# A change to a kernel

A Trainium2 kernel in raw Bass. Each change is traced through the code before it is run; then its result is given, and at the end why.

## The inputs

From the reference program:

~~~python
D_MODEL = 1024
BATCH = 1
SEQ = 1024
DEPTH = 2
DEC_BATCH = 8
DEC_SEQ = 16
PAST_LEN = 128
CHUNK = 64
Q_BLOCK = 128
N_MIXERS = 2
N_MLA = (DEPTH + 1) // 2
N_SB = DEPTH // 2
MLA_HEADS = 8
MLA_NOPE = 128
MLA_ROPE = 64
MLA_V = 128
MLA_Q_LORA = 512
MLA_KV_LORA = 256
MLA_IN = MLA_Q_LORA + MLA_KV_LORA + MLA_ROPE
ROPE_THETA = 10000.0
SB_HEADS = 16
SB_HEAD_DIM = 64
SB_WIDTH = SB_HEADS * SB_HEAD_DIM
D_FF = 4 * D_MODEL
EPS = 1e-6
kernel_name = 'hybrid_mla_stickbreaking_streaming_step'
_drawn_inputs = setup_inputs
def setup_inputs(seed: int = 0) -> dict:
    key = jax.random.key(seed)
    ks = jax.random.split(key, 24)
    f32 = jnp.float32
    def w(k, shape, fan_in):
        return jax.random.normal(k, shape, f32) * (fan_in ** -0.5)
    def gain(k, shape):
        return 1.0 + 0.1 * jax.random.normal(k, shape, f32)
    return {
        'x_prompt': jax.random.normal(ks[0], (BATCH, SEQ, D_MODEL), f32),
        'x_sample': jax.random.normal(ks[1], (DEC_BATCH, DEC_SEQ, D_MODEL), f32),
        'cache_mla_ckv': jax.random.normal(ks[2], (N_MLA, DEC_BATCH, PAST_LEN, MLA_KV_LORA), f32),
        'cache_mla_krope': jax.random.normal(ks[3], (N_MLA, DEC_BATCH, PAST_LEN, MLA_ROPE), f32),
        'cache_sb_k': jax.random.normal(ks[4], (N_SB, DEC_BATCH, PAST_LEN, SB_HEADS, SB_HEAD_DIM), f32),
        'cache_sb_v': jax.random.normal(ks[5], (N_SB, DEC_BATCH, PAST_LEN, SB_HEADS, SB_HEAD_DIM), f32),
        'norm_mix': gain(ks[6], (DEPTH, D_MODEL)),
        'norm_mlp': gain(ks[7], (DEPTH, D_MODEL)),
        'norm_final': gain(ks[8], (D_MODEL,)),
        'mla_w_in': w(ks[9], (N_MLA, D_MODEL, MLA_IN), D_MODEL),
        'mla_g_q': gain(ks[10], (N_MLA, MLA_Q_LORA)),
        'mla_w_qb': w(ks[11], (N_MLA, MLA_Q_LORA, MLA_HEADS * (MLA_NOPE + MLA_ROPE)), MLA_Q_LORA),
        'mla_g_kv': gain(ks[12], (N_MLA, MLA_KV_LORA)),
        'mla_w_kvb': w(ks[13], (N_MLA, MLA_KV_LORA, MLA_HEADS * (MLA_NOPE + MLA_V)), MLA_KV_LORA),
        'mla_w_o': w(ks[14], (N_MLA, MLA_HEADS * MLA_V, D_MODEL), MLA_HEADS * MLA_V),
        'sb_w_in': w(ks[15], (N_SB, D_MODEL, 3 * SB_WIDTH), D_MODEL),
        'sb_w_o': w(ks[16], (N_SB, SB_WIDTH, D_MODEL), SB_WIDTH),
        'mlp_w_up': w(ks[17], (DEPTH, D_MODEL, D_FF), D_MODEL),
        'mlp_w_down': w(ks[18], (DEPTH, D_FF, D_MODEL), D_FF),
    }
def setup_inputs(seed=0):
    import zlib
    import numpy as np
    out = dict(_drawn_inputs(seed))
    spreads = {}
    factors = {'mla_g_q': 3.319}
    for name, (base, spread) in spreads.items():
        noise = np.random.default_rng([zlib.crc32(name.encode()), seed]).standard_normal(out[name].shape)
        drawn = base * np.exp(spread * noise) if base else spread * noise
        out[name] = __import__('jax').numpy.asarray(drawn.astype(out[name].dtype))
    for name, factor in factors.items():
        out[name] = (out[name] * factor).astype(out[name].dtype)
    return out
~~~

## The kernel

This version passes the check below. Parts that the changes do not touch are left out, as marked.

~~~python
from contextlib import ExitStack
import numpy as np
import concourse.bass as bass
from concourse import mybir
F32 = mybir.dt.float32
F32R = mybir.dt.float32r
BF16 = mybir.dt.bfloat16
ACT = mybir.ActivationFunctionType
ALU = mybir.AluOpType
AX = mybir.AxisListType
P = 128
D_MODEL = 1024
KT = D_MODEL // P
SEQ = 1024
DEC_BATCH, DEC_SEQ, PAST = 8, 16, 128
NPT = SEQ // P
NT = NPT + 1
TOK = NT * P
HEADS, NOPE, ROPE, VDIM = 8, 128, 64, 128
# ... lines 20 to 22 left out
SB_HEADS, SB_DIM = 16, 64
D_FF = 4 * D_MODEL
# ... lines 25 to 31 left out
GQ = 2 * P
# ... lines 33 to 44 left out
        self.sem, self.credit = nc.alloc_semaphore(name), credit
    def start(self, engine):
        engine.sem_inc(self.sem, self.credit)
    def wait(self, engine, count):
        engine.wait_ge(self.sem, count + self.credit)
def mla_input_stage(nc, io, scratch, raw):
    with nc.cleanup_on_exit(), ExitStack() as ctx:
        def sb(name, shape, dt=F32):
            return ctx.enter_context(nc.sbuf_tensor(name, shape, dt))
# ... lines 54 to 81 left out
        half = sb("a_half", [P, 1])
        bank = ctx.enter_context(nc.psum_tensor("a_ps", [P, 8, 512], F32))
# ... lines 84 to 90 left out
        ident = io["ident"]
# ... lines 92 to 101 left out
        def _(sp):
# ... lines 103 to 132 left out
            def store(t):
                sp.wait_ge(s["a_ckv"], t + 1)
                c_out = io["new_p_ckv"][0, 0, t * P:(t + 1) * P, :] if t < NPT else \
                    io["new_s_ckv"][0].rearrange("b s d -> (b s) d")
                sp.dma_start(c_out, ckv[t % 2][:]).then_inc(s[f"a_st{t % 2}"], 16)
                sp.wait_ge(s["a_kr"], t + 1)
                k_out = io["new_p_krope"][0, 0, t * P:(t + 1) * P, :] if t < NPT else \
                    io["new_s_krope"][0].rearrange("b s d -> (b s) d")
                sp.dma_start(k_out, kr[t % 2][:, 0:ROPE]).then_inc(s[f"a_st{t % 2}"], 16)
# ... lines 142 to 251 left out
        def _(dve):
# ... lines 253 to 264 left out
            def latents_lo(t):
                cols = slice(t * P, (t + 1) * P)
# ... lines 267 to 408 left out
def score_columns(q):
    used = (q + 1) * P
    keys = max(used, 2 * P)
# ... lines 412 to 424 left out
STEPS = 2 * NPT
T_TASKS = tasks_before(STEPS)
GROUPS = STEPS // 2
def raw_weights(nc, ctx):
    return [ctx.enter_context(nc.sbuf_tensor(f"raw_{n}", shape, F32)) for n, shape in (
# ... lines 430 to 436 left out
def mla_attention_stage(nc, io, scratch, raw):
    PAIRS = HEADS // 2
# ... lines 439 to 443 left out
    with nc.cleanup_on_exit(), ExitStack() as ctx:
        def sb(name, shape, dt=F32):
            return ctx.enter_context(nc.sbuf_tensor(name, shape, dt))
# ... lines 447 to 457 left out
        bank = ctx.enter_context(nc.psum_tensor("b_ps", [P, 8, 512], F32))
        score = [bank[:, 2 * u:2 * u + 2, :].rearrange("p b c -> p (b c)") for u in range(2)]
        cqT, ckvT, krT, ident = io["cqT"], io["ckvT"], io["krT"], io["ident"]
        def signal(name, credit=0):
            return Signal(nc, name, credit)
# ... lines 463 to 467 left out
        s_done = signal("b_s")
# ... lines 469 to 471 left out
        t_done, t_hi, t_lo = signal("b_t"), signal("b_t_hi"), signal("b_t_lo", 3)
        zero_done = signal("b_zero")
        pv_done, o_done = signal("b_pv", 2), signal("b_o", 1)
        o_out = [signal(f"b_o_out{u}", 16) for u in range(2)]
        def task_bank(m):
            return bank[:, 4 + m % 3, :]
# ... lines 478 to 485 left out
        def _(sp):
# ... lines 487 to 491 left out
            def store(i, g):
                o_done.wait(sp, i * GROUPS + g + 1)
                cols = slice((g % 4) * GQ, (g % 4 + 1) * GQ)
                sp.dma_start(scratch["oT"][2 * i + g // 4, :, cols], o_st[g % 2][:]).then_inc(
                    o_out[g % 2].sem, 16)
# ... lines 497 to 520 left out
        def _(act):
            exp_done.start(act)
            o_done.start(act)
            def project_hi(i, n):
                proj.wait(act, PROJ * i + n + 1)
                ps = project_bank(n)
# ... lines 527 to 589 left out
        def _(dve):
# ... lines 591 to 596 left out
            def project_lo(i, n):
# ... lines 598 to 600 left out
                ps = project_bank(n)
# ... lines 602 to 667 left out
        def _(pe):
            proj.start(pe)
            pv_done.start(pe)
            def project(i, n, first=False):
# ... lines 672 to 675 left out
                ps = project_bank(n)
# ... lines 677 to 694 left out
            def body(i, is_last):
                def scores(n):
# ... lines 697 to 700 left out
                    for at, width, key in chunks:
                        out = score[n % 2][:, at:at + width]
                        keys = slice(key, key + width)
# ... lines 704 to 720 left out
                def values(g):
# ... lines 722 to 757 left out
def mla_sample_stage(nc, io, scratch):
    assert (PAST + DEC_SEQ - 1) // CHUNK <= PAST // CHUNK
    with nc.cleanup_on_exit(), ExitStack() as ctx:
        def sb(name, shape, dt=F32):
            return ctx.enter_context(nc.sbuf_tensor(name, shape, dt))
        def signal(name, credit=0):
            return Signal(nc, name, credit)
# ... lines 765 to 778 left out
        bank = ctx.enter_context(nc.psum_tensor("c_ps", [P, 8, 512], F32))
        q_smp, ckvT, krT, ident = io["q_smp"], io["ckvT"], io["krT"], io["ident"]
# ... lines 781 to 785 left out
        s_done, nmax, nbias, exp_done = (signal(f"c_{n}") for n in ("s", "nm", "nb", "e"))
        recip, normed, t_done, t_out = (signal(f"c_{n}") for n in ("rc", "nd", "t", "to"))
        pv_done, lat_out, o_done, o_out, stored = (signal(f"c_{n}") for n in ("pv", "lo", "o", "oo", "st"))
        block = ctx.enter_context(nc.Block())
        @block.sync
        def _(sp):
            for j in range(4):
                cols = slice(2 * j * (NOPE + VDIM), 2 * (j + 1) * (NOPE + VDIM))
# ... lines 794 to 857 left out
        def _(dve):
# ... lines 859 to 861 left out
            def new_keys(b):
                cols = slice(SEQ + b * DEC_SEQ, SEQ + (b + 1) * DEC_SEQ)
# ... lines 864 to 888 left out
        def _(pe):
# ... lines 890 to 904 left out
            def keys(b):
# ... lines 906 to 928 left out
            def values(b):
# ... lines 930 to 963 left out
class NormToFeatures:
    def __init__(self, nc, ctx, name, x, gain, xn, junk, h_t, bank, ident):
        self.x, self.gain, self.xn, self.junk, self.h_t, self.bank = x, gain, xn, junk, h_t, bank
        self.ident = ident
        self.stat = ctx.enter_context(nc.sbuf_tensor(f"{name}_stat", [P, NT, 3], F32))
        self.half = ctx.enter_context(nc.sbuf_tensor(f"{name}_half", [P, 1], F32))
# ... lines 970 to 1016 left out
def tokens_split(nc, ctx, name):
    hi = ctx.enter_context(nc.sbuf_tensor(f"{name}_h", [P, KT, TOK], F32R))
    with nc.sbuf_tensor(f"{name}_raw", [P, KT, TOK], F32) as raw:
        pass
    return raw, (hi, ctx.enter_context(nc.sbuf_tensor(f"{name}_l", [P, KT, TOK], F32R)))
def output_and_mlp_stage(nc, io, scratch, layer, w_o, load_x, tokens, next_gain):
    final = layer == 1
    CH = 4
    CHUNKS = D_FF // (CH * P)
    GROUP = TOK // 3
# ... lines 1027 to 1031 left out
    with nc.cleanup_on_exit(), ExitStack() as ctx:
        name = f"m{layer}"
        def sb(n, shape, dt=F32, stack=ctx):
            return stack.enter_context(nc.sbuf_tensor(f"{name}_{n}", shape, dt))
        def signal(n, credit=0):
            return Signal(nc, f"{name}_{n}", credit)
# ... lines 1038 to 1061 left out
        bank = ctx.enter_context(nc.psum_tensor(f"{name}_ps", [P, 8, 512], F32))
# ... lines 1063 to 1080 left out
        def _(sp):
# ... lines 1082 to 1092 left out
            if load_x:
                rows = io["x_prompt"][0].rearrange("(t p) d -> p t d", p=P)
# ... lines 1095 to 1105 left out
            def body(c, last):
# ... lines 1107 to 1115 left out
                if final:
                    for t in range(NT):
                        norm_2.normed.wait(sp, t + 1)
                        rows = io["y_prompt"][0, t * P:(t + 1) * P, :] if t < NPT else \
# ... lines 1120 to 1125 left out
        def _(act):
            relu_done.start(act)
            def output_hi(t):
                g = [a <= t < b for a, b in O_PIECES].index(True)
                cols = slice(t * P, (t + 1) * P)
                o_in[g].wait(act, 16)
                act.copy(h_t[0][:, :, cols], o_raw[:, :, cols]).then_inc(o_hi.sem, 1)
            for k in range(KT):
                w_in[k].wait(act, 16)
                act.copy(w_o_t[k][1][0][:], w_o_t[k][0][:]).then_inc(w_hi.sem, 1)
# ... lines 1136 to 1146 left out
            def body(c, last):
                def up_split(j):
                    up_in.wait(act, 16 * (CH * c + j + 1))
                    up_done.wait(act, 3 * (CH * c + j) - 3)
                    act.copy(w_up[j % 2][0][:], up_raw[:]).then_inc(up_hi.sem, 1)
                up_split(0)
                up_split(1)
                for j in range(CH):
                    dn_in.wait(act, 16 * (CH * c + j + 1))
                    dn_done.wait(act, DOWN + DOWN * c)
                    act.copy(w_dn[j][0][:], dn_raw[:]).then_inc(dn_hi.sem, 1)
# ... lines 1158 to 1207 left out
        def _(dve):
# ... lines 1209 to 1211 left out
            def add(t, half, count):
                n = HALVES * t + half
                dn_done.wait(dve, count + n + 1)
                cols = slice(half * 512, (half + 1) * 512)
                dve.tensor_tensor(x[:, t, cols], bank[:, 4 + n % 3, :], x[:, t, cols], ALU.add).then_inc(
# ... lines 1217 to 1241 left out
            def body(c, last):
                for n in range(12):
                    j, g = n // 3, n % 3
                    cols = slice(g * GROUP, (g + 1) * GROUP)
# ... lines 1246 to 1265 left out
        def _(pe):
            up_done.start(pe)
            dn_done.start(pe)
            def down(t, half, w, weights, count, ready=None):
                n = HALVES * t + half
                added.wait(pe, count + n - 2)
# ... lines 1272 to 1278 left out
            for t in range(NT):
                o_lo.wait(pe, t + 1)
                for half in range(HALVES):
                    down(t, half, h_t, [w for _, w in w_o_t], 0,
                         (lambda k: w_lo[k % 2].wait(pe, k // 2 + 1)) if t == half == 0 else None)
# ... lines 1284 to 1311 left out
def sb_operands(nc, ctx, name):
    q = ctx.enter_context(nc.sbuf_tensor(f"{name}_q", [P, 2, SEQ], F32R))
    k = [ctx.enter_context(nc.sbuf_tensor(f"{name}_k{s}", [P, 2, SEQ], F32R)) for s in "hl"]
    return q, k, ctx.enter_context(nc.sbuf_tensor(f"{name}_v", [P, NPT, 2 * SB_DIM], F32))
QK_LOADS = 12
def load_queries_keys(sp, scratch, operands, p, done):
    q, k, _ = operands
    for a in range(2):
        dims = slice(a * SB_DIM, (a + 1) * SB_DIM)
        for s in range(2):
            rows = slice(s * SB_DIM, (s + 1) * SB_DIM)
            sp.dma_start(f32(q[rows, a, :]), scratch["sb_q"][bass.ds(p, 1), s, dims, 0:SEQ].rearrange(
                "o c t -> (o c) t")).then_inc(done, 16)
            for twice in range(2):
                rows = slice(twice * SB_DIM, (twice + 1) * SB_DIM)
                sp.dma_start(f32(k[s][rows, a, :]), scratch["sb_k"][bass.ds(p, 1), s, dims, :].rearrange(
                    "o c t -> (o c) t")).then_inc(done, 16)
def load_values(sp, io, operands, p, done):
    sp.dma_start(operands[2][:], io["new_p_sb_v"][0, 0].rearrange("(t p) h c -> p t (h c)", p=P)[
        :, :, bass.ds(p * 2 * SB_DIM, 2 * SB_DIM)]).then_inc(done, 16)
def sb_input_stage(nc, io, scratch, h_t, sample):
    WIDTH = 512
# ... lines 1334 to 1336 left out
    COLS = TOK // 3
    TASKS = []
# ... lines 1339 to 1356 left out
    def count(test, n, slot=None):
        return sum(test(m) for m in range(max(n, 0)) if slot is None or m % 3 == slot)
    def halves_stored(m):
        return to_halves(m) or turned(m)
    with nc.cleanup_on_exit(), ExitStack() as ctx:
        def sb(name, shape, dt=F32, stack=ctx):
            return stack.enter_context(nc.sbuf_tensor(name, shape, dt))
        def signal(name, credit=0):
            return Signal(nc, name, credit)
# ... lines 1366 to 1369 left out
        for u in range(2 * PIECES):
# ... lines 1371 to 1373 left out
            with nc.sbuf_tensor(f"d_w{u}raw", [P, 2, WIDTH], F32) as raw:
# ... lines 1375 to 1378 left out
        bank = ctx.enter_context(nc.psum_tensor("d_ps", [P, 8, 512], F32))
        w_in = [signal(f"d_w_in{u}") for u in range(2 * PIECES)]
        w_hi, w_lo = signal("d_w_hi"), [signal("d_wlo_dve"), signal("d_wlo_pool")]
        done, rows_out, smp_out = signal("d_done"), signal("d_rows_out"), signal("d_smp_out")
# ... lines 1383 to 1387 left out
        def task_bank(n):
            return bank[:, 4 + n % 4, :]
# ... lines 1390 to 1397 left out
        def _(sp):
# ... lines 1399 to 1404 left out
            def store_rows(n):
                kind, g, t = TASKS[n]
                cols = slice((g % 2) * WIDTH, (g % 2 + 1) * WIDTH)
                rows = io[f"new_{'s' if t == NPT else 'p'}_sb_{kind}"][0].rearrange("b s h c -> (b s) (h c)")
                at = 0 if t == NPT else t * P
                rows_out.wait(sp, count(to_rows, n + 1))
                sp.dma_start(rows[at:at + P, cols], rows_st[n % 3][:]).then_inc(rows_stored[n % 3].sem, 16)
# ... lines 1412 to 1425 left out
            for n in range(N):
# ... lines 1427 to 1429 left out
                if to_halves(n):
                    lo_out.wait(sp, count(to_halves, n + 1))
                    store_halves(n)
                if n >= 1 and turned(n - 1):
                    kt_lo.wait(sp, count(turned, n))
# ... lines 1435 to 1438 left out
                if n == PRELOAD_AT:
                    for u in range(3):
                        half_stored[u].wait(sp, 32 * count(halves_stored, LAST, u))
                        rows_stored[u].wait(sp, 16 * count(to_rows, LAST, u))
                    done.wait(sp, LAST)
                    load_queries_keys(sp, scratch, first_pair, 0, first_in.sem)
                    load_values(sp, io, first_pair, 0, first_in.sem)
            for u in range(3):
                rows_stored[u].wait(sp, 16 * count(to_rows, N, u))
                half_stored[u].wait(sp, 32 * count(halves_stored, N, u))
            first_in.wait(sp, 16 * (QK_LOADS + 1))
        @block.scalar
        def _(act):
            def weights_hi(piece):
                w_in[piece % (2 * PIECES)].wait(act, 16 * (piece // (2 * PIECES) + 1))
                raw, hi, _ = w[piece % (2 * PIECES)]
                act.copy(hi[:], raw[:]).then_inc(w_hi.sem, 1)
            def turned_hi(n):
# ... lines 1457 to 1464 left out
                half_stored[n % 3].wait(act, 32 * count(halves_stored, n, n % 3))
                act.copy(half_st[n % 3][0][:], turn_bank(m)).then_inc(kt_hi.sem, 1)
            for piece in range(PIECES):
                weights_hi(piece)
            for n in range(N):
# ... lines 1470 to 1474 left out
                if to_halves(n):
                    half_stored[n % 3].wait(act, 32 * count(halves_stored, n, n % 3))
                    act.copy(half_st[n % 3][0][:, 0:COLS], task_bank(n)[:, 0:COLS]).then_inc(hi_out.sem, 1)
                if to_sample(n):
                    act.copy(q_smp[:, PAIRS_W * g + t // 3, :], task_bank(n)[:, COLS - P:COLS]).then_inc(
                        smp_out.sem, 1)
                if to_rows(n):
                    rows_stored[n % 3].wait(act, 16 * count(to_rows, n, n % 3))
                    act.copy(rows_st[n % 3][:], task_bank(n)).then_inc(rows_out.sem, 1)
# ... lines 1484 to 1496 left out
        def _(dve):
            for piece in range(0, PIECES, 2):
                weights_rest(dve, piece)
            for n in range(N):
                kind, g, t = TASKS[n]
                hi, lo = (x[:, 0:COLS] for x in half_st[n % 3])
                if to_halves(n):
                    hi_out.wait(dve, count(to_halves, n + 1))
                    if to_sample(n):
                        smp_out.wait(dve, count(to_sample, n + 1))
                    dve.tensor_tensor(lo, task_bank(n)[:, 0:lo.shape[1]], f32(hi), ALU.subtract).then_inc(
                        lo_out.sem, 1)
                if n >= 1 and turned(n - 1):
                    hi, lo = half_st[(n - 1) % 3]
                    kt_hi.wait(dve, count(turned, n))
# ... lines 1512 to 1514 left out
        def _(pe):
            def turn(n):
                m = n - K_FIRST
                rows_out.wait(pe, count(to_rows, n + 1))
                if m >= 2:
                    if turned(n - 2):
                        kt_lo.wait(pe, count(turned, n - 1))
                    else:
                        kt_smp.wait(pe, TASKS[n - 2][1] - 1)
# ... lines 1524 to 1527 left out
            for n in range(N):
                kind, g, t = TASKS[n]
                if n >= 4:
                    if to_halves(n - 4):
                        lo_out.wait(pe, count(to_halves, n - 3))
                    else:
                        rows_out.wait(pe, count(to_rows, n - 3))
                for k in range(KT):
# ... lines 1536 to 1539 left out
                    if kind == "q":
                        at, cols = (t // 3) * P, slice((t % 3) * COLS, (t % 3 + 1) * COLS)
# ... lines 1542 to 1550 left out
class SbSchedule:
    PAIRS = SB_HEADS // 2
    PAIR_STEPS = 2 * NPT
    STEPS = 2 * PAIR_STEPS
    UNITS, GROUPS = STEPS // 2, STEPS // 4
# ... lines 1556 to 1559 left out
    SAMPLE_STEPS = 4
# ... lines 1561 to 1568 left out
    def chunks(cls, n):
        keys = max((cls.where(n)[2] + 1) * P, 2 * P)
# ... lines 1571 to 1586 left out
    def sample_task(cls, n):
# ... lines 1588 to 1590 left out
        return kind, f + cls.SAMPLE_STEPS * (n // cls.STEPS)
# ... lines 1592 to 1596 left out
    def before(cls, n):
# ... lines 1598 to 1602 left out
    def count(cls, m, *wanted):
        kinds = cls.kinds()
        bodies, rest = divmod(m, len(kinds))
        return bodies * sum(k in wanted for k in kinds) + sum(k in wanted for k in kinds[:rest])
# ... lines 1607 to 1610 left out
    def task_of(cls, kind, f):
        return cls.before(cls.step_of(kind, f) + 1) - 1
def sb_attention_stage(nc, io, scratch, first_pair, sample):
    S = SbSchedule
    BODIES = S.PAIRS // 2
    TASKS = S.before(S.STEPS)
    TURNS = [2 * 2 * NPT, 2 * NPT]
    HALF = S.PAIRS // 2
    ROWS = 2 * DEC_SEQ
    SMP = slice(SEQ, TOK)
    with nc.cleanup_on_exit(), ExitStack() as ctx:
        def sb(name, shape, dt=F32):
            return ctx.enter_context(nc.sbuf_tensor(name, shape, dt))
        def signal(name, credit=0):
            return Signal(nc, name, credit)
# ... lines 1626 to 1634 stand in the diff
        rest = [sb(f"e_r{u}", [P, SEQ + 1]) for u in range(2)]
        o_st = [sb(f"e_o{u}", [P, GQ]) for u in range(2)]
        zero = sb("e_zero", [P, 1])
        by_batch = [x[:].rearrange("p a (b q) -> p a b q", b=DEC_BATCH) for x in sample]
        q_mask = sb("e_qmask", [P, HALF, 2])
        q_z = [sb(f"e_qz{u}", [P, HALF, 2, DEC_SEQ]) for u in range(2)]
        keysT = [sb(f"e_kT{u}", [P, HALF, KEYS]) for u in range(2)]
        keep_s = sb("e_us", [P, KEYS])
# ... lines 1643 to 1648 stand in the diff
        qk_in, v_in = signal("e_qk_in"), signal("e_v_in")
        s_done = signal("e_s")
        kept, taken = signal("e_kept"), signal("e_taken")
        scanned, weighted = signal("e_scan", 4), signal("e_weighted", 2)
        t_done, t_out = signal("e_t", 4), [signal("e_t_act", 2), signal("e_t_dve", 2)]
# ... lines 1654 to 1662 stand in the diff
            used = (S.where(n)[2] + 1) * P
            c = S.chunks_before(n)
            return [(c + j, key, min(width, used - key), bank[:, (c + j) % 4, 0:width])
                    for j, (key, width) in enumerate(S.chunks(n))]
        def take(n):
            q, c = S.where(n)[2], S.chunks_before(n) % S.TAKE
            first = c * 512 + (P if q == 4 else 0)
            return take_ring[:, first:first + (q + 1) * P]
        def slot(m):
            m %= TASKS
            return m % 3 if m < TASKS - 1 else 1
        def task_bank(m):
            return bank[:, 4 + slot(m), :]
        def emptied(pe, i, m):
            before = next(b for b in range(m - 1, m - 6, -1) if slot(b) == slot(m))
            kind = S.kinds()[before % TASKS]
            if kind == "prompt":
# ... lines 1680 to 1686 stand in the diff
            return next(j for n in range(S.STEPS) for j in range(len(S.tasks(n))) if S.before(n) + j == m % TASKS)
        def copies(m, u):
            bodies, rest = divmod(m, TASKS)
            return bodies * TURNS[u] + sum(
                S.tasks(n)[j][0] == "prompt" and j == u and S.before(n) + j < rest
                for n in range(S.STEPS) for j in range(len(S.tasks(n))))
        def copied(engine, i, kind, f):
            smp_out.wait(engine, 3 * S.SAMPLE_STEPS * i + S.count(
                S.before(S.STEPS * (f // S.SAMPLE_STEPS)) + S.task_of(kind, f % S.SAMPLE_STEPS) + 1,
                "keys", "scores", "turn"))
        def batch(i, f):
            return 2 * i + f // 2
        def turned_rows(n, task):
            s0, at = task[0][1], (n % 2) * P
# ... lines 1701 to 1706 stand in the diff
            body(BODIES - 1, True)
        block = ctx.enter_context(nc.Block())
        @block.sync
        def _(sp):
            def store(i, g):
                o_done.wait(sp, S.GROUPS * i + g + 1)
# ... lines 1713 to 1749 stand in the diff
            sp.sem_inc(v_in.sem, 16)
# ... lines 1751 to 1757 stand in the diff
                x.wait(sp, 16 * BODIES * S.GROUPS // 2)
            smp_stored.wait(sp, 16)
        @block.scalar
        def _(act):
            o_done.start(act)
            smp_out.start(act)
            t_out[0].start(act)
            def weights(i, n, piece):
                c, key, used, z = pieces(n)[piece]
                if c >= S.TAKE or n >= S.AHEAD + S.OUTPUT_LAG:
                    t_done.wait(act, TASKS * i + S.turned_by(c - S.TAKE))
                s_done.wait(act, CHUNKS * i + c + 1)
# ... lines 1770 to 1772 left out
            def sample(i, kind, f, ps):
                if kind == "keys":
                    act.copy(keysT[f % 2][:, :, 0:PAST], ps.rearrange("p (a c) -> p a c", a=HALF)).then_inc(
                        smp_out.sem, 1)
                elif kind == "scores":
                    scanned_s.wait(act, S.SAMPLE_STEPS * i + f)
                    act.activation(keep_s[:], ps[:, 0:KEYS], ACT.Sigmoid, scale=-SB_SCALE).then_inc(kept_s.sem, 1)
                    act.activation(take_s[f % 2][:], ps[:, 0:KEYS], ACT.Sigmoid, scale=SB_SCALE).then_inc(
                        smp_out.sem, 1)
                elif kind == "turn":
                    act.copy(wT[:, 0, :], ps[:, 0:P]).then_inc(turned_s.sem, 1)
                    act.copy(wT[0:DEC_SEQ, 1, :], ps[0:DEC_SEQ, P:2 * P]).then_inc(smp_out.sem, 1)
            def transposed(i, n, j):
                kind, task = S.tasks(n)[j]
                m = S.before(n) + j
                if kind == "values" or kind == "prompt" and j == 1:
                    return
                t_done.wait(act, TASKS * i + m + 1)
                if kind != "prompt":
                    sample(i, kind, task, task_bank(m))
                    return
                pv_done.wait(act, S.GROUPS * i + n // 4 - 1)
                act.copy(turned_rows(n, task), turned_in(m, task)).then_inc(t_out[0].sem, 1)
            def output(i, g):
                pv_done.wait(act, S.GROUPS * i + g + 1)
                o_out[g % 2].wait(act, 16 * (S.GROUPS // 2 * i + g // 2))
                act.copy(o_st[g % 2][:], bank[:, 7, 0:GQ]).then_inc(o_done.sem, 1)
# ... lines 1800 to 1807 left out
                    if n % 4 == 3:
                        output(i, n // 4)
                    if not (last and n + S.OUTPUT_LAG >= S.STEPS):
                        step(i, n + S.OUTPUT_LAG, last)
            const_done.wait(act, 4)
            for n in range(S.AHEAD):
                for j in range(len(S.chunks(n))):
                    weights(0, n, j)
# ... lines 1816 to 1821 stand in the diff
            weighted_s.start(pool)
            def queries(i, f):
                b, half = batch(i, f), slice(f % 2 * HALF, (f % 2 + 1) * HALF)
                shape = [P, HALF, 2, DEC_SEQ]
                pool.tensor_tensor(
                    q_z[f % 2][:],
                    by_batch[0][:, half, b, :].rearrange("p c (o q) -> p c o q", o=1).broadcast_to(shape),
                    q_mask[:].rearrange("p c (r o) -> p c r o", o=1).broadcast_to(shape),
                    ALU.mult).then_inc(queries_set.sem, 1)
                pool.tensor_copy(keysT[f % 2][:, :, PAST:KEYS], by_batch[1][:, half, b, :]).then_inc(new_set.sem, 1)
            def weigh_sample(i, f):
                scanned_s.wait(pool, S.SAMPLE_STEPS * i + f + 1)
# ... lines 1834 to 1836 left out
            def weigh(i, n):
                used = (S.where(n)[2] + 1) * P
                scanned.wait(pool, CHUNKS * i + S.chunks_before(n + 1))
                taken.wait(pool, CHUNKS * i + S.chunks_before(n + 1))
# ... lines 1841 to 1843 left out
            def body(i, last):
                for n in range(S.STEPS):
                    if not (last and n + S.AHEAD >= S.STEPS):
                        weigh(i, n + S.AHEAD)
                    for f in range(S.SAMPLE_STEPS):
                        if n == S.step_of("scores", f) + 2:
                            weigh_sample(i, f)
                    for f in range(S.SAMPLE_STEPS):
                        if n == S.step_of("keys", f):
# ... lines 1853 to 1855 left out
            for a in range(2):
                pool.memset(q_mask[a * SB_DIM:(a + 1) * SB_DIM, :, a:a + 1], 1.0).then_inc(mask_done.sem, 1)
# ... lines 1858 to 1862 left out
        def _(dve):
            scanned.start(dve)
            scanned_s.start(dve)
            smp_o.start(dve)
# ... lines 1867 to 1874 left out
            def transposed(i, n):
                kind, task = S.tasks(n)[1]
                m = S.before(n) + 1
                t_done.wait(dve, TASKS * i + m + 1)
                pv_done.wait(dve, S.GROUPS * i + n // 4 - 1)
                dve.tensor_copy(turned_rows(n, task), turned_in(m, task)).then_inc(t_out[1].sem, 1)
            def scan(i, n, piece):
# ... lines 1882 to 1884 left out
                kept.wait(dve, CHUNKS * i + c + 1)
                at, start = SEQ - total + key, 1.0
                if key + used < total:
                    scanned.wait(dve, CHUNKS * i + c)
                    start = rest[n % 2][:, at + used:at + used + 1]
                dve.tensor_tensor_scan(rest[n % 2][:, at:at + used][:, ::-1], keep[:, 0:used][:, ::-1],
                                       zero[:].broadcast_to([P, used]), start, ALU.mult, ALU.add).then_inc(
                                           scanned.sem, 1)
            def scan_sample(i, f):
                kept_s.wait(dve, S.SAMPLE_STEPS * i + f + 1)
                weighted_s.wait(dve, S.SAMPLE_STEPS * i + f)
# ... lines 1896 to 1914 stand in the diff
                        sample_outputs(i, n - 1)
                    for j in range(2):
                        if j < len(S.chunks(n + S.AHEAD)) and not (last and n + S.AHEAD >= S.STEPS):
                            scan(i, n + S.AHEAD, j)
                        if j == 0 and S.tasks(n)[1:] and S.tasks(n)[1][0] == "prompt":
                            transposed(i, n)
                    for f in range(S.SAMPLE_STEPS):
                        if n == S.step_of("scores", f) + 1:
                            scan_sample(i, f)
            for n in range(S.AHEAD):
# ... lines 1925 to 1930 stand in the diff
            t_done.start(pe)
            ident = io["ident"]
            def scores(i, n, piece):
                pair, a, q = S.where(n)
                if n % S.PAIR_STEPS == 0:
                    qk_in.wait(pe, 16 * QK_LOADS * (2 * i + n // S.PAIR_STEPS + 1))
                c, key, used, z = pieces(n)[piece]
                scanned.wait(pe, CHUNKS * i + c - 3)
                masked = key + used == (q + 1) * P
                for k in k_tt[pair]:
                    last = pe.matmul(z, q_st[pair][:, a, q * P:(q + 1) * P], k[:, a, key:key + z.shape[1]],
                                     start=k is k_tt[pair][0], stop=k is k_tt[pair][1] and not masked)
                if masked:
                    last = pe.matmul(z[:, used - P:used], io["ident16"][:], io["causal_mask"][:, 0:P],
                                     start=False, stop=True)
                last.then_inc(s_done.sem, 1)
# ... lines 1947 to 1953 stand in the diff
                new_set.wait(pe, S.SAMPLE_STEPS * i + f + 1)
                copied(pe, i, "keys", f)
                z = ps[:, 0:KEYS]
                for c in range(HALF):
                    pe.matmul(z[c * ROWS:(c + 1) * ROWS, :], q_z[f % 2][:, c, :, :].rearrange("p r q -> p (r q)"),
                              keysT[f % 2][:, c, :], start=True, stop=False)
                pe.matmul(z[:, PAST:KEYS], io["ident16"][:], io["causal_mask"][:, P:P + DEC_SEQ],
                          start=False, stop=True).then_inc(t_done.sem, 1)
            def sample_turn(i, f, ps):
                weighted_s.wait(pe, S.SAMPLE_STEPS * i + f + 1)
                pe.transpose(ps[:, 0:P], take_s[f % 2][:, 0:PAST], ident[:])
# ... lines 1965 to 1977 stand in the diff
                m = S.before(n) + j
                emptied(pe, i, m)
                if kind != "prompt":
                    SAMPLE[kind](i, task, task_bank(m))
                    return
                weighted.wait(pe, S.STEPS * i + n + 1)
                for c, (k, _) in enumerate(task):
                    t = pe.transpose(task_bank(m)[:, c * P:(c + 1) * P], take(n)[:, k * P:(k + 1) * P], ident[:])
                t.then_inc(t_done.sem, 1)
            def values(i, g, quarter):
                pair, last_q = g // (S.GROUPS // 2), 2 * (g % 4) + 1
                order = [(last_q, 0)] + [(k, k + 1) for k in range(last_q)]
                if quarter == 0:
                    for u in range(2):
                        t_out[u].wait(pe, TURNS[u] * i + copies(S.before(4 * g + 4), u))
                    if g % (S.GROUPS // 2) == 0:
                        v_in.wait(pe, 16 * (2 * i + pair + 1))
                    o_done.wait(pe, S.GROUPS * i + g)
                for k, slot in order[len(order) * quarter // 4:len(order) * (quarter + 1) // 4]:
                    for a in range(2):
                        rows = slice(a * SB_DIM, (a + 1) * SB_DIM)
                        done = pe.matmul(bank[rows, 7, 0:GQ], v[pair][:, k, rows], pt[2 * (g % 2) + a][:, slot, :],
                                         start=k == last_q, stop=k == last_q - 1)
                if quarter == 3:
                    done.then_inc(pv_done.sem, 1)
            def step(i, n, last, values_of=None):
                for j in range(3):
# ... lines 2005 to 2008 left out
                    if j == 0 and values_of is not None:
                        values(i, values_of // 4, values_of % 4)
            def body(i, last):
                for n in range(S.STEPS):
                    step(i, n + S.VALUES_LAG, last, n)
            const_done.wait(pe, 8)
            for n in range(S.AHEAD):
                for j in range(len(S.chunks(n))):
                    scores(0, n, j)
# ... lines 2018 to 2023 stand in the diff
    with ExitStack() as ctx:
        def sb(name, shape, dt=F32):
            return ctx.enter_context(nc.sbuf_tensor(name, shape, dt))
        io["ident"] = sb("ident", [P, P])
        io["ident16"] = sb("ident16", [P, P], BF16)
        io["chunk_mask"] = sb("chunk_mask", [P, P], BF16)
        io["causal_mask"] = sb("causal_mask", [P, P + DEC_SEQ], BF16)
        scratch = {
            "qr": nc.dram_tensor("scratch_qr", (HEADS, P, TOK), F32, kind="Internal").ap(),
            "oT": nc.dram_tensor("scratch_oT", (KT, P, TOK), F32, kind="Internal").ap(),
        }
        for name, shape in (("sb_q", (SB_HEADS // 2, 2, P, TOK)), ("sb_k", (SB_HEADS // 2, 2, P, SEQ))):
            scratch[name] = nc.dram_tensor(f"scratch_{name}", shape, F32, kind="Internal").ap()
        with ExitStack() as mla:
            io["cqT"] = [mla.enter_context(nc.sbuf_tensor(f"cqT{s}", [P, QT, TOK], F32R)) for s in "hl"]
            io["ckvT"] = [mla.enter_context(nc.sbuf_tensor(f"ckvT{s}", [P, CT, TOK], F32R)) for s in "hl"]
            io["krT"] = [mla.enter_context(nc.sbuf_tensor(f"krT{s}", [P, TOK], F32R)) for s in "hl"]
            raw = raw_weights(nc, mla)
            mla_input_stage(nc, io, scratch, raw)
            io["q_smp"] = mla.enter_context(nc.sbuf_tensor("q_smp", [P, HEADS, P], F32))
            mla_attention_stage(nc, io, scratch, raw)
            mla_sample_stage(nc, io, scratch)
        io["x"] = sb("x", [P, NT, D_MODEL])
        with ExitStack() as first:
            tokens = tokens_split(nc, first, "h0")
            output_and_mlp_stage(nc, io, scratch, 0, io["mla_w_o"][0], True, tokens, io["norm_mix"][1:2, :])
            with ExitStack() as heads:
                sample = sample_rows(nc, heads, "d")
                first_pair = sb_input_stage(nc, io, scratch, tokens[1], sample)
        sb_attention_stage(nc, io, scratch, first_pair, sample)
        tokens = tokens_split(nc, ctx, "h1")
        output_and_mlp_stage(nc, io, scratch, 1, io["sb_w_o"][0], False, tokens,
                             io["norm_final"].rearrange("(o d) -> o d", o=1))
_INS = ["x_prompt", "x_sample", "cache_mla_ckv", "cache_mla_krope", "cache_sb_k", "cache_sb_v",
        "norm_mix", "norm_mlp", "norm_final", "mla_w_in", "mla_g_q", "mla_w_qb", "mla_g_kv",
        "mla_w_kvb", "mla_w_o", "sb_w_in", "sb_w_o", "mlp_w_up", "mlp_w_down"]
_OUTS = [("y_prompt", (1, SEQ, D_MODEL)), ("y_sample", (DEC_BATCH, DEC_SEQ, D_MODEL)),
         ("new_p_ckv", (1, 1, SEQ, KV_LORA)), ("new_p_krope", (1, 1, SEQ, ROPE)),
         ("new_p_sb_k", (1, 1, SEQ, SB_HEADS, SB_DIM)), ("new_p_sb_v", (1, 1, SEQ, SB_HEADS, SB_DIM)),
         ("new_s_ckv", (1, DEC_BATCH, DEC_SEQ, KV_LORA)), ("new_s_krope", (1, DEC_BATCH, DEC_SEQ, ROPE)),
         ("new_s_sb_k", (1, DEC_BATCH, DEC_SEQ, SB_HEADS, SB_DIM)),
         ("new_s_sb_v", (1, DEC_BATCH, DEC_SEQ, SB_HEADS, SB_DIM))]
def shape_constants():
    half = ROPE // 2
# ... lines 2068 to 2088 left out
    arrays, io = {}, {}
# ... lines 2090 to 2095 left out
        io[name] = nc.dram_tensor(name, shape, F32, kind="ExternalOutput").ap()
# ... lines 2097 to 2099 left out
~~~

## The check

Each version is built for the chip and then run in the instruction-level simulator with its race detector on. The run must end, and the outputs must be finite and agree with the reference within bounds. A version can fail by a data race, a semaphore race, a deadlock, NaN or inf, wrong values, a read of memory that it has not written, or a refusal by the build. The simulator fills memory that was never written with NaN and refuses most reads of bytes that still belong to an earlier tile. The race detector takes semaphore waits and drains, with what follows from them, as order. Queue order serves between TensorE's matmuls and transposes, except in the row-tile case below; on another engine it does not order a compute instruction's write after an earlier compute instruction's read, whatever the distance. It also counts as data races, when nothing orders them, two engines on one PSUM bank and 32-partition quadrant, reads included; two matmuls from different row tiles of one tiling mode into one bank and quadrant; and two Pool instructions in which different Q7 cores both read or both write the same 16 partitions, the cores being counted from each operand's start partition. A wait on an engine's compute instruction covers its earlier compute instructions. Most reads of SBUF or PSUM bytes last written under another tensor's name are refused, padding included.

## Change 1, to the kernel above

~~~diff
--- before.py
+++ after.py
@@ -1626,9 +1626,9 @@
         operands = [first_pair, sb_operands(nc, ctx, "e_second")]
         q_st, k_tt, v = zip(*operands)
         pt = [sb(f"e_pt{u}", [P, NPT, GQ]) for u in range(4)]
-        cache_k = sb("e_ck", [P, S.PAIRS, P])
-        cache_v = sb("e_cv", [P, S.PAIRS, P])
-        new_v = sb("e_nv", [DEC_SEQ, S.PAIRS, P])
+        cache_k = [sb(f"e_ck{u}", [P, S.PAIRS, P]) for u in range(2)]
+        cache_v = [sb(f"e_cv{u}", [P, HALF, P]) for u in range(2)]
+        new_v = [sb(f"e_nv{u}", [DEC_SEQ, HALF, P]) for u in range(2)]
         sample_rows(nc, ctx, "e")
         sb_operands(nc, ctx, "e_first")
         take_ring = sb("e_b", [P, S.TAKE * 512])
@@ -1643,6 +1643,7 @@
         take_s = [sb(f"e_bs{u}", [P, KEYS]) for u in range(2)]
         rest_s = sb("e_rs", [P, KEYS + 1])
         wT = sb("e_wT", [P, 2, P])
+        o_rows = sb("e_orows", [P, DEC_BATCH, 2, P])
         o_smp = sb("e_osmp", [P, S.PAIRS, DEC_BATCH, DEC_SEQ])
         bank = ctx.enter_context(nc.psum_tensor("e_ps", [P, 8, 512], F32))
         CHUNKS = S.chunks_before(S.STEPS)
@@ -1654,9 +1655,10 @@
         pv_done, o_done = signal("e_pv", 2), signal("e_o", 1)
         ck_in, cv_in = signal("e_ck_in"), signal("e_cv_in")
         mask_done, queries_set, new_set = signal("e_qmask"), signal("e_qset"), signal("e_nset")
-        smp_out, smp_o = signal("e_smp_out", 1), signal("e_smp_o", 2)
+        smp_out, smp_o = signal("e_smp_out", 1), signal("e_smp_o", 1)
         kept_s, scanned_s, weighted_s = signal("e_kept_s"), signal("e_scan_s", 1), signal("e_weighted_s", 1)
         turned_s, smp_stored = signal("e_turned_s"), signal("e_smp_st")
+        rows_turned, rows_out = signal("e_rows_turned"), signal("e_rows_out")
         const_done = signal("e_const")
         o_out = [signal(f"e_o_out{u}", 16) for u in range(2)]
         def pieces(n):
@@ -1680,7 +1682,7 @@
                 u = copier(before)
                 t_out[u].wait(pe, TURNS[u] * i + copies(before + 1, u))
             elif kind == "values":
-                smp_o.wait(pe, 2 * (S.SAMPLE_STEPS * i + S.count(before + 1, "values")))
+                smp_o.wait(pe, S.SAMPLE_STEPS * i + S.count(before + 1, "values"))
             else:
                 smp_out.wait(pe, 3 * S.SAMPLE_STEPS * i + S.count(before + 1, "keys", "scores", "turn"))
         def copier(m):
@@ -1701,6 +1703,11 @@
             return pt[n // 2 % 4][:, s0:s0 + len(task), at:at + P]
         def turned_in(m, task):
             return task_bank(m)[:, 0:len(task) * P].rearrange("p (s c) -> p s c", c=P)
+        def sample_half(u):
+            b = slice(u * DEC_BATCH // 2, (u + 1) * DEC_BATCH // 2)
+            return o_smp[:, :, b, :].rearrange("p a b q -> p b a q")
+        def sample_turned(u):
+            return bank[:, u, :].rearrange("p (b a q) -> p b a q", b=DEC_BATCH // 2, q=DEC_SEQ)
         def bodies(engine, body):
             with engine.Fori(0, BODIES - 1) as i:
                 body(i, False)
@@ -1713,37 +1720,56 @@
                 cols = slice((g % 4) * GQ, (g % 4 + 1) * GQ)
                 sp.dma_start(scratch["oT"][2 * i + g // 4, :, cols], o_st[g % 2][:]).then_inc(
                     o_out[g % 2].sem, 16)
-            def load_cache_k(i, f, b):
-                if f is not None:
-                    t_done.wait(sp, TASKS * i + S.task_of("keys", f) + 1)
-                sp.dma_start(cache_k[:].rearrange("p a c -> p (a c)"), io["cache_sb_k"][
+            def load_cache_k(u, b):
+                sp.dma_start(cache_k[u][:].rearrange("p a c -> p (a c)"), io["cache_sb_k"][
                     0, bass.ds(b, 1)].rearrange("o s h c -> (o s) (h c)")).then_inc(ck_in.sem, 16)
-            def load_cache_v(i, f, b):
-                if f is not None:
-                    t_done.wait(sp, TASKS * i + S.task_of("values", f) + 1)
-                sp.dma_start(cache_v[:].rearrange("p a c -> p (a c)"), io["cache_sb_v"][
-                    0, bass.ds(b, 1)].rearrange("o s h c -> (o s) (h c)")).then_inc(cv_in.sem, 16)
-                sp.dma_start(new_v[:].rearrange("p a c -> p (a c)"), io["new_s_sb_v"][
-                    0, bass.ds(b, 1)].rearrange("o s h c -> (o s) (h c)")).then_inc(cv_in.sem, 16)
+            def load_cache_v(u, b):
+                heads = slice(u * 2 * HALF, (u + 1) * 2 * HALF)
+                sp.dma_start(cache_v[u][:].rearrange("p a c -> p (a c)"), io["cache_sb_v"][
+                    0, bass.ds(b, 1), :, heads].rearrange("o s h c -> (o s) (h c)")).then_inc(cv_in.sem, 16)
+                sp.dma_start(new_v[u][:].rearrange("p a c -> p (a c)"), io["new_s_sb_v"][
+                    0, bass.ds(b, 1), :, heads].rearrange("o s h c -> (o s) (h c)")).then_inc(cv_in.sem, 16)
+            def next_keys(i, u):
+                t_done.wait(sp, TASKS * i + S.task_of("keys", 2 * u + 1) + 1)
+                load_cache_k(u, 2 * i + 2 + u)
+            def next_values(i, f):
+                t_done.wait(sp, TASKS * i + S.task_of("values", f) + 1)
+                load_cache_v(f % 2, 2 * i + f // 2 + 1)
+            def next_pair(i, pair):
+                s_done.wait(sp, CHUNKS * i + CHUNKS // 2 * (pair + 1))
+                load_queries_keys(sp, scratch, operands[pair], 2 * i + pair + 2, qk_in.sem)
+            def next_pair_values(i, pair):
+                pv_done.wait(sp, S.GROUPS * i + S.GROUPS // 2 * (pair + 1))
+                load_values(sp, io, operands[pair], 2 * i + pair + 2, v_in.sem)
             def body(i, last):
-                load_cache_k(i, 1, 2 * i + 1)
-                for pair in range(2):
-                    for g in range(4):
-                        if g == 2 and not last:
-                            s_done.wait(sp, CHUNKS * i + CHUNKS // 2 * (pair + 1))
-                            load_queries_keys(sp, scratch, operands[pair], 2 * i + pair + 2, qk_in.sem)
-                        if pair == 0 and g == 2 and not last:
-                            load_cache_k(i, 3, 2 * i + 2)
-                        if pair == 1 and g == 1:
-                            load_cache_v(i, 1, 2 * i + 1)
-                        store(i, 4 * pair + g)
-                    if not last:
-                        pv_done.wait(sp, S.GROUPS * i + S.GROUPS // 2 * (pair + 1))
-                        load_values(sp, io, operands[pair], 2 * i + pair + 2, v_in.sem)
                 if not last:
-                    load_cache_v(i, 3, 2 * i + 2)
-            load_cache_k(0, None, 0)
-            load_cache_v(0, None, 0)
+                    next_keys(i, 0)
+                store(i, 0)
+                if not last:
+                    next_keys(i, 1)
+                    next_pair(i, 0)
+                store(i, 1)
+                next_values(i, 0)
+                store(i, 2)
+                next_values(i, 1)
+                store(i, 3)
+                if not last:
+                    next_pair_values(i, 0)
+                store(i, 4)
+                if not last:
+                    next_values(i, 2)
+                    next_pair(i, 1)
+                store(i, 5)
+                if not last:
+                    next_values(i, 3)
+                store(i, 6)
+                store(i, 7)
+                if not last:
+                    next_pair_values(i, 1)
+            load_cache_k(0, 0)
+            for u in range(2):
+                load_cache_v(u, 0)
+            load_cache_k(1, 1)
             for x in o_out:
                 x.start(sp)
             sp.sem_inc(qk_in.sem, 16 * QK_LOADS)
@@ -1751,7 +1777,7 @@
             load_queries_keys(sp, scratch, operands[1], 1, qk_in.sem)
             load_values(sp, io, operands[1], 1, v_in.sem)
             bodies(sp, body)
-            smp_o.wait(sp, 2 * S.SAMPLE_STEPS * BODIES)
+            rows_out.wait(sp, 2)
             sp.dma_start(scratch["oT"][:, :, SMP].rearrange("h p c -> p h c"),
                          o_smp[:].rearrange("p a b q -> p a (b q)")).then_inc(smp_stored.sem, 16)
             for x in o_out:
@@ -1816,6 +1842,8 @@
             for n in range(S.OUTPUT_LAG):
                 step(0, n, False)
             bodies(act, body)
+            rows_turned.wait(act, 2)
+            act.copy(sample_half(1), sample_turned(1)).then_inc(rows_out.sem, 1)
         @block.gpsimd
         def _(pool):
             weighted.start(pool)
@@ -1896,19 +1924,13 @@
                 dve.tensor_tensor_scan(rest_s[:, 0:KEYS][:, ::-1], keep_s[:][:, ::-1],
                                        zero[:].broadcast_to([P, KEYS]), 1.0, ALU.mult, ALU.add).then_inc(
                                            scanned_s.sem, 1)
-            def output_sample(i, f, ps):
-                for a in range(2):
-                    rows = slice(a * SB_DIM, (a + 1) * SB_DIM)
-                    dve.tensor_copy(
-                        o_smp[rows, f % 2 * HALF:(f % 2 + 1) * HALF, batch(i, f), :],
-                        ps[rows, 0:HALF * ROWS].rearrange("p (c i q) -> p c i q", c=HALF, i=2)[
-                            :, :, a, :]).then_inc(smp_o.sem, 1)
             def sample_outputs(i, n):
                 for j, (kind, task) in enumerate(S.tasks(n)):
                     m = S.before(n) + j
                     if kind == "values":
                         t_done.wait(dve, TASKS * i + m + 1)
-                        output_sample(i, task, task_bank(m))
+                        dve.tensor_copy(o_rows[:, batch(i, task), task % 2, :], task_bank(m)[:, 0:P]).then_inc(
+                            smp_o.sem, 1)
             def body(i, last):
                 for n in range(S.STEPS):
                     if n:
@@ -1925,6 +1947,8 @@
                 for j in range(len(S.chunks(n))):
                     scan(0, n, j)
             bodies(dve, body)
+            rows_turned.wait(dve, 1)
+            dve.tensor_copy(sample_half(0), sample_turned(0)).then_inc(rows_out.sem, 1)
         @block.tensor
         def _(pe):
             pv_done.start(pe)
@@ -1947,7 +1971,8 @@
             def sample_keys(i, f, ps):
                 ck_in.wait(pe, 16 * (batch(i, f) + 1))
                 for c in range(HALF):
-                    last = pe.transpose(ps[:, c * P:(c + 1) * P], cache_k[:, f % 2 * HALF + c, :], ident[:])
+                    last = pe.transpose(ps[:, c * P:(c + 1) * P], cache_k[f // 2 % 2][:, f % 2 * HALF + c, :],
+                                        ident[:])
                 last.then_inc(t_done.sem, 1)
             def sample_scores(i, f, ps):
                 queries_set.wait(pe, S.SAMPLE_STEPS * i + f + 1)
@@ -1965,13 +1990,27 @@
                 pe.transpose(ps[0:DEC_SEQ, P:2 * P], take_s[f % 2][:, PAST:KEYS], ident[:]).then_inc(t_done.sem, 1)
             def sample_values(i, f, ps):
                 copied(pe, i, "turn", f)
-                cv_in.wait(pe, 32 * (batch(i, f) + 1))
+                cv_in.wait(pe, 32 * (S.SAMPLE_STEPS * i + f + 1))
+                rows = [slice(c * ROWS, (c + 1) * ROWS) for c in range(HALF)]
                 for c in range(HALF):
-                    pair, cols = f % 2 * HALF + c, slice(c * ROWS, (c + 1) * ROWS)
-                    pe.matmul(ps[:, cols], cache_v[:, pair, :], wT[:, 0, cols], start=True, stop=False)
-                    last = pe.matmul(ps[:, cols], new_v[:, pair, :], wT[0:DEC_SEQ, 1, cols],
+                    pe.matmul(ps[rows[c], 0:P], wT[:, 0, rows[c]], cache_v[f % 2][:, c, :], start=True, stop=False)
+                for c in range(HALF):
+                    last = pe.matmul(ps[rows[c], 0:P], wT[0:DEC_SEQ, 1, rows[c]], new_v[f % 2][:, c, :],
                                      start=False, stop=True)
                 last.then_inc(t_done.sem, 1)
+            def turn_rows(u):
+                smp_o.wait(pe, S.SAMPLE_STEPS * BODIES)
+                scanned.wait(pe, CHUNKS * BODIES)
+                columns = ident[:].rearrange("p (c a q) -> p c a q", a=2, q=DEC_SEQ)
+                out = sample_turned(u)
+                for b in range(DEC_BATCH // 2):
+                    for half in range(2):
+                        for a in range(2):
+                            rows = slice(a * SB_DIM, (a + 1) * SB_DIM)
+                            last = pe.matmul(out[rows, b, half * HALF:(half + 1) * HALF, :],
+                                             o_rows[:, u * DEC_BATCH // 2 + b, half, rows], columns[:, :, a, :],
+                                             start=True, stop=True)
+                last.then_inc(rows_turned.sem, 1)
             SAMPLE = {"keys": sample_keys, "scores": sample_scores, "turn": sample_turn, "values": sample_values}
             def turn(i, n, j):
                 kind, task = S.tasks(n)[j]
@@ -2018,6 +2057,8 @@
             for n in range(S.VALUES_LAG):
                 step(0, n, False)
             bodies(pe, body)
+            for u in range(2):
+                turn_rows(u)
 def sample_rows(nc, ctx, name):
     return [ctx.enter_context(nc.sbuf_tensor(f"{name}_smp_{x}", [P, SB_HEADS // 2, P], F32)) for x in "qk"]
 def build(nc, io):
~~~

### Trace

1. The hunks in order.
 - Allocation: `cache_k` becomes two [P, 8, 128] buffers, `cache_v` two [P, 4, 128], `new_v` two [16, 4, 128]. They stand before `sample_rows(nc, ctx, "e")` and `sb_operands(nc, ctx, "e_first")`.
 - `o_rows` [P, 8, 2, 128] is added.
 - Signals: `smp_o` credit 2 becomes 1; `rows_turned` and `rows_out` are new.
 - `emptied`: the values wait counts 1 per task.
 - `sample_half` and `sample_turned` view `o_smp` and banks 0, 1.
 - SP: loads per slot and a new body order; the final store waits `rows_out` 2.
 - ACT and DVE: one evacuation each after the bodies.
 - DVE: `output_sample` becomes one copy into `o_rows`.
 - PE: the slot index in `sample_keys`, swapped operands in `sample_values`, new `turn_rows`.

2. `smp_o` counts. Each values task now does one copy with one increment, and `emptied` waits `SAMPLE_STEPS * i + count` plus credit 1, which `smp_o.start(dve)` supplies. For i=0 and the first values task the wait is for 1+1=2, reached after that copy. `turn_rows` waits 4·4=16 plus 1, reached after the last copy. The counts agree.

3. `sample_values`. Does the swap stay legal? The stationary operand `wT[:, 0, rows[c]]` is 128 partitions by 32 columns, and the moving operand `cache_v[f % 2][:, c, :]` is 128 by 128. The output is `ps[32c:32c+32, 0:128]`, starting at 0, 32, 64, 96. The second matmul contracts 16 partitions from partition 0. Each c has its own quadrant, so `start=True` clears only that quadrant's bits; the Trainium skill's PSUM page gives the zero region as bank × quadrants. Four opens followed by four accumulations therefore keep their sums.

4. `turn_rows`. `o_rows[:, b, half, rows]` is [128, 64], and `columns[:, :, a, :]` selects identity columns c·32+a·16+q. The output row is the head dimension and the column is (c, q), row index c·32+a·16+q. This matches the layout of `wT` rows (c, a, q), as the old `p (c i q)` view did. Each output is 64 columns in bank u, and 4·8·16 = 512 fills it. `scanned.wait(pe, CHUNKS * BODIES)` covers the last scan; whether ACT's reads of banks 0 and 1 are covered follows from DVE scanning what ACT kept and Pool taking both. DVE evacuates bank 0 and ACT bank 1, each after its own `rows_turned` count. No collision shows.

5. Slot reuse on SP. `next_values(i, f)` waits for values task f, then loads slot f%2 with batch 2i+f//2+1. For f=0, 1 that is batch 2i+1; for f=2, 3 it is 2i+2. `cv_in` reaches 32·(4i+f+1) in that order. `next_keys(i, u)` waits for keys task 2u+1, the last reader of slot u. The buffers are not overwritten early. At the start, though, two `ck_in` loads and four `cv_in` loads are outstanding while PE waits for 16 and 32. Different increments could meet these waits, since the Trainium skill's DMA page says completion is not FIFO per issuing engine. The existing `qk_in` shares one semaphore across pair loads in a similar way, so how the detector treats one queue's loads is not settled by the printed lines. This remains a possible fault.

6. Addresses. `sample` and `first_pair` are passed into the stage, but the stacks `heads` and `first` have closed. The unused results of `sample_rows(nc, ctx, "e")` and `sb_operands(nc, ctx, "e_first")` look like reservations of those same bytes. Do they still coincide? The stack `first` and the attention stage's own stack both start right after `x`.
 - Earlier stage, bytes per partition after `x`: `h0_h` 8·1152·4 = 36,864 and `h0_l` 36,864, so `d_smp_q` begins at 73,728 and `d_smp_k` at 77,824, ending at 81,920. The temporary `h0_raw` is released and overlaid by `h0_l`.
 - Before the change: `e_second` 8,192+16,384+4,096 = 28,672; `pt` 4·8,192 = 32,768; the caches 3·4,096 = 12,288. The total is 73,728, exactly where `d_smp_q` starts.
 - After: 61,440 + `cache_k` 8,192 + `cache_v` 4,096 = 73,728, then `new_v` 2·2,048 reaches 77,824.
 So `e_nv0` occupies 73,728 to 75,776 and `e_nv1` 75,776 to 77,824: together exactly `d_smp_q`. `e_smp_q` now covers `d_smp_k`.

7. Could the overlap be harmless, with `d_smp_q` dead by then? `by_batch` is built from `sample`, and `queries` reads `by_batch[0][:, half, b, :]` over all 128 partitions for every batch. The new values go to partitions 0 to 15, which it also reads. For f=0, b=0, half 0 covers pairs 0 to 3, bytes 73,728 to 75,776, the whole of `e_nv0`. The bytes are live.

8. Does anything order the two? SP issues `load_cache_v(0, 0)` and `load_cache_v(1, 0)` before the bodies, with no wait on Pool. Their completion goes to `cv_in`, which among the printed lines only PE waits on, in `sample_values`. That task for f=0 needs the turn, the weights, the scores and hence `queries_set` from this very `queries(0, 0)`. So Pool's read cannot come after the `cv_in` wait. Lines 1853 to 1855 around the call are left out, but a wait there on the values task would close a cycle. The DMA write of `e_nv0` on partitions 0 to 15 and Pool's read of `d_smp_q` are unordered.

9. Consequence by timing. If the load lands first, Pool reads bytes last written under `e_nv0`, which is also refused. If Pool reads first, the write follows unordered. Either way f=2 and f=3 later read bytes 0 to 15 holding value rows. The other reservations still cover `d_smp_k`, and `first_pair` if it follows directly.

10. SBUF growth is 4,096 + 8,192 bytes, and the total cannot be formed because `TAKE` is left out. The final `oT` store waits for both evacuations.

11. Ranking: the overlap of `new_v` with the live sample queries is certain. It shows as an unordered DMA write and Pool read on every schedule, and as a refused read when the load lands first. The shared `cv_in` and `ck_in` counts are a lesser possibility. The forecast is a data race, with the refused read the close alternative.

Verdict before the run: it fails with a data race (chance of passing: 6 in 100).

### Result

The version failed with a semaphore race.

~~~text
SemaphoreRace: PE (I-12692) waits for semaphore $112 e_ck_in >= 16, which can be met by SP (I-10251) (incremented it to 16) and also by SP (I-10256) (incremented it to 32): on hardware the wait may pass after either.
~~~

## Trying a fix

Step 5 left this open: `load_cache_k(0, 0)` and `load_cache_k(1, 1)` are both issued before anything orders them, so either DMA can bring `e_ck_in` to the 16 that PE awaits. `cv_in` repeats the slip, with two pairs of loads outstanding at PE's wait for 32. A repair needs one semaphore per buffer, so each next load follows PE's use of that buffer. Step 6's overlap is a second fault: `new_v` pushes `e_smp_q` off the live `d_smp_q`.

~~~diff
--- before.py
+++ after.py
@@ -1629,7 +1629,7 @@
         cache_k = [sb(f"e_ck{u}", [P, S.PAIRS, P]) for u in range(2)]
         cache_v = [sb(f"e_cv{u}", [P, HALF, P]) for u in range(2)]
-        new_v = [sb(f"e_nv{u}", [DEC_SEQ, HALF, P]) for u in range(2)]
         sample_rows(nc, ctx, "e")
         sb_operands(nc, ctx, "e_first")
+        new_v = [sb(f"e_nv{u}", [DEC_SEQ, HALF, P]) for u in range(2)]
         take_ring = sb("e_b", [P, S.TAKE * 512])
         rest = [sb(f"e_r{u}", [P, SEQ + 1]) for u in range(2)]
@@ -1654,5 +1654,5 @@
         t_done, t_out = signal("e_t", 4), [signal("e_t_act", 2), signal("e_t_dve", 2)]
         pv_done, o_done = signal("e_pv", 2), signal("e_o", 1)
-        ck_in, cv_in = signal("e_ck_in"), signal("e_cv_in")
+        ck_in, cv_in = ([signal(f"e_{n}_in{u}") for u in range(2)] for n in ("ck", "cv"))
         mask_done, queries_set, new_set = signal("e_qmask"), signal("e_qset"), signal("e_nset")
         smp_out, smp_o = signal("e_smp_out", 1), signal("e_smp_o", 1)
@@ -1723,11 +1723,11 @@
             def load_cache_k(u, b):
                 sp.dma_start(cache_k[u][:].rearrange("p a c -> p (a c)"), io["cache_sb_k"][
-                    0, bass.ds(b, 1)].rearrange("o s h c -> (o s) (h c)")).then_inc(ck_in.sem, 16)
+                    0, bass.ds(b, 1)].rearrange("o s h c -> (o s) (h c)")).then_inc(ck_in[u].sem, 16)
             def load_cache_v(u, b):
                 heads = slice(u * 2 * HALF, (u + 1) * 2 * HALF)
                 sp.dma_start(cache_v[u][:].rearrange("p a c -> p (a c)"), io["cache_sb_v"][
-                    0, bass.ds(b, 1), :, heads].rearrange("o s h c -> (o s) (h c)")).then_inc(cv_in.sem, 16)
+                    0, bass.ds(b, 1), :, heads].rearrange("o s h c -> (o s) (h c)")).then_inc(cv_in[u].sem, 16)
                 sp.dma_start(new_v[u][:].rearrange("p a c -> p (a c)"), io["new_s_sb_v"][
-                    0, bass.ds(b, 1), :, heads].rearrange("o s h c -> (o s) (h c)")).then_inc(cv_in.sem, 16)
+                    0, bass.ds(b, 1), :, heads].rearrange("o s h c -> (o s) (h c)")).then_inc(cv_in[u].sem, 16)
             def next_keys(i, u):
                 t_done.wait(sp, TASKS * i + S.task_of("keys", 2 * u + 1) + 1)
@@ -1970,5 +1970,5 @@
                 last.then_inc(s_done.sem, 1)
             def sample_keys(i, f, ps):
-                ck_in.wait(pe, 16 * (batch(i, f) + 1))
+                ck_in[f // 2 % 2].wait(pe, 16 * (i + f // S.SAMPLE_STEPS + 1))
                 for c in range(HALF):
                     last = pe.transpose(ps[:, c * P:(c + 1) * P], cache_k[f // 2 % 2][:, f % 2 * HALF + c, :],
@@ -1991,5 +1991,5 @@
             def sample_values(i, f, ps):
                 copied(pe, i, "turn", f)
-                cv_in.wait(pe, 32 * (S.SAMPLE_STEPS * i + f + 1))
+                cv_in[f % 2].wait(pe, 32 * (batch(i, f) + 1))
                 rows = [slice(c * ROWS, (c + 1) * ROWS) for c in range(HALF)]
                 for c in range(HALF):
~~~

Each key buffer is loaded once a body and each value buffer twice, which the new counts 16·(i + f//4 + 1) and 32·(batch + 1) follow; every reload waits for the buffer's last reader. The four cache buffers fill 12,288 bytes again, so both reservations return to their old places, and total space is unchanged. The risks are a left-out use of `ck_in` or `cv_in`, and the earlier `next_pair(i, 0)`, whose shared `qk_in` might race. A pass is likelier than not. Chance of passing: 70 in 100.

The patched version passed the check.

The run confirms that the patched version passes in the simulator; it was not run on a chip. The patch cures the fault: each buffer's loads have a semaphore of their own, no wait is added, and both slots' loads may still be in flight together. It gives up no part of the change. A semaphore per buffer was not the only repair, as the try has it: a wait on SP for each slot's load before the next slot's is issued, the reloads included, would order the increments too, at the price of the overlap between the loads. Moving `new_v` follows from the byte count, but no run tested that hunk or the `cv_in` split alone.

## Why change 1 failed

Among equal increments, as the loads' 16 here, an uncounted one is safe only if it is ordered after the wait or after the counted increments. The Trainium skill's DMA page says that completion is not FIFO per issuing engine and asks for one semaphore per in-flight slot; it reports stale reads observed on trn2 from such sharing. Before the change, every key load after the first waited `t_done` for the previous batch's last keys task.

The trace in hindsight. Step 5 found the place but left it open: "how the detector treats one queue's loads is not settled by the printed lines". It had just cited the page that settles the hazard on a chip. Its likeness to `qk_in` was not checked: the prologue meets that semaphore's first 192 by `sp.sem_inc(qk_in.sem, 16 * QK_LOADS)`, leaving only pair 1's loads outstanding there, whereas two slots' loads are outstanding against the first `ck_in` wait. Step 11 therefore ranked a certain fault as "a lesser possibility" and forecast a data race in its place.

Steps 6 to 9 name a second fault, `new_v` over the live sample queries. Step 6's arithmetic holds on recount: 16,384 bytes of cache buffers stand where 12,288 stood. Step 7 overstates one read: for one batch `queries` reads 16 of each pair's 128 elements, which is 64 bytes in each 512 and not the whole of `e_nv0`. Step 9's "bytes 0 to 15" are partitions 0 to 15. The overlap stands without these. No run shows it: the failing version's run reported the semaphore race alone, and the patched version lacks the overlap, since `new_v` moves behind the reservations.

Step 4's reason for ACT's reads of banks 0 and 1 rests on ACT lines that are left out; in the printed lines, PE's earlier `weighted.wait`, behind Pool's `scanned.wait` and `taken.wait`, also orders PE after what ACT kept and took.

To carry over. When a change turns one DMA buffer into two, count the loads outstanding on their shared semaphore at each consumer's wait. If a later slot's load can be in flight at a wait meant for an earlier one, queue order on the issuing engine does not protect it.
